# A change to a kernel

A Trainium2 kernel in raw Bass for eight cores. Each change is traced through the code before it is run; then its result is given, and at the end why.

## The inputs

From the reference program:

~~~python
D_MODEL = 1024
BATCH = 8
SEQ = 2048
DEPTH = 2
CHUNK = 64
N_MIXERS = 2
N_LAYERS_A = (DEPTH + 1) // 2
N_LAYERS_B = DEPTH // 2
RMS_EPS = 1e-6
GLA_HEADS = 4
KEY_DIM = D_MODEL // 2
VALUE_DIM = D_MODEL
HEAD_K = KEY_DIM // GLA_HEADS
HEAD_V = VALUE_DIM // GLA_HEADS
GATE_RANK = 16
GATE_NORMALIZER = 16.0
PROJ_A = 2 * KEY_DIM + 2 * VALUE_DIM + GATE_RANK
SPLITS_A = (KEY_DIM, 2 * KEY_DIM, 2 * KEY_DIM + VALUE_DIM, 2 * KEY_DIM + 2 * VALUE_DIM)
CONV_DIM = D_MODEL
CONV_WIDTH = 3
D_FF = 2816
FFN_CONV_WIDTH = 3
kernel_name = 'hybrid_gla_shortconv_convffn_trunk'
def setup_inputs(seed: int = 0) -> dict:
    key = jax.random.key(seed)
    ks = jax.random.split(key, 20)
    nrm = jax.random.normal
    f32 = jnp.float32
    d = D_MODEL
    return {
        'x': nrm(ks[0], (BATCH, SEQ, d), f32),
        'a_norm': 1.0 + 0.05 * nrm(ks[1], (N_LAYERS_A, d), f32),
        'a_w_in': nrm(ks[2], (N_LAYERS_A, d, PROJ_A), f32) * d ** -0.5,
        'a_w_gate_up': nrm(ks[3], (N_LAYERS_A, GATE_RANK, KEY_DIM), f32) * GATE_RANK ** -0.5,
        'a_b_gate': 0.1 * nrm(ks[4], (N_LAYERS_A, KEY_DIM), f32),
        'a_gn': 1.0 + 0.05 * nrm(ks[5], (N_LAYERS_A, VALUE_DIM), f32),
        'a_w_out': nrm(ks[6], (N_LAYERS_A, VALUE_DIM, d), f32) * VALUE_DIM ** -0.5,
        'b_norm': 1.0 + 0.05 * nrm(ks[7], (N_LAYERS_B, d), f32),
        'b_w_in': nrm(ks[8], (N_LAYERS_B, d, 3 * CONV_DIM), f32) * d ** -0.5,
        'b_conv': nrm(ks[9], (N_LAYERS_B, CONV_WIDTH, CONV_DIM), f32) * CONV_WIDTH ** -0.5,
        'b_w_out': nrm(ks[10], (N_LAYERS_B, CONV_DIM, d), f32) * CONV_DIM ** -0.5,
        'f_norm': 1.0 + 0.05 * nrm(ks[11], (DEPTH, d), f32),
        'f_w_up': nrm(ks[12], (DEPTH, d, 2 * D_FF), f32) * d ** -0.5,
        'f_conv': nrm(ks[13], (DEPTH, FFN_CONV_WIDTH, D_FF), f32) * FFN_CONV_WIDTH ** -0.5,
        'f_w_down': nrm(ks[14], (DEPTH, D_FF, d), f32) * D_FF ** -0.5,
        'final_norm': 1.0 + 0.05 * nrm(ks[15], (d,), f32),
    }
~~~

## The kernel

This version passes the check below. Parts that the changes do not touch are left out, as marked.

~~~python
from contextlib import ExitStack
import numpy as np
import concourse.bass as bass
import concourse.mybir as mybir
from concourse.bass_utils import run_bass_kernel_spmd
F32 = mybir.dt.float32
BF16 = mybir.dt.bfloat16
AF = mybir.ActivationFunctionType
ALU = mybir.AluOpType
D = 1024
T = 2048
NCORES = 8
KC = 8
DFF = 2816
NJ = 22
EPS = 1e-6
HEADS = 4
DK = 128
DV = 256
CH = 64
PROJ_A = 3088
NSLOT = 16
VC = {}
_c = 0
for _name, _n in [("a_gn", 8), ("b_conv0", 8), ("b_conv1", 8), ("b_conv2", 8),
                  ("f_conv00", 22), ("f_conv01", 22), ("f_conv02", 22),
                  ("f_conv10", 22), ("f_conv11", 22), ("f_conv12", 22)]:
    VC[_name] = _c
    _c += _n
NV = _c
NCONST = 128 + 128 + 2
GNORM = {"a_norm": 0, "f_norm0": 1, "b_norm": 2, "f_norm1": 3, "final_norm": 4}
NTT = T // 128
class Tok:
    __slots__ = ("sem", "val")
    def __init__(self, sem, val):
        self.sem = sem
        self.val = val
class Buf:
    __slots__ = ("name", "w", "r")
    def __init__(self, name=""):
        self.name = name
        self.w = None
        self.r = {}
class Q:
    def __init__(self, nc, eng, name, is_pe=False):
        self.eng = eng
        self.sem = nc.alloc_semaphore("q_" + name)
        self.n = 0
        self.seen = {}
        self.is_pe = is_pe
        self.name = name
    def wait(self, tok):
        if tok is None:
            return
        if self.seen.get(tok.sem, 0) >= tok.val:
            return
        self.eng.wait_ge(tok.sem, tok.val)
        self.seen[tok.sem] = tok.val
    def deps(self, reads, writes):
        for b in reads:
            self.wait(b.w)
        for b in writes:
            if b.w is not None and not (self.is_pe and b.w.sem is self.sem):
                self.wait(b.w)
            for s, t in b.r.items():
                if s is self.sem:
                    continue
                self.wait(t)
    def done(self, ins, reads, writes):
        self.n += 1
        ins.then_inc(self.sem, 1)
        tok = Tok(self.sem, self.n)
        for b in reads:
            b.r[self.sem] = tok
        for b in writes:
            b.w = tok
            b.r = {}
        return tok
    def op(self, reads, writes, fn):
        self.deps(reads, writes)
        return self.done(fn(), reads, writes)
class DmaQ:
    def __init__(self, nc, eng, name, nsem):
        self.eng = eng
        self.sems = [nc.alloc_semaphore("d_%s%d" % (name, i)) for i in range(nsem)]
        self.cnt = [0] * nsem
        self.i = 0
        self.seen = {}
    def wait(self, tok):
        if tok is None:
            return
        if self.seen.get(tok.sem, 0) >= tok.val:
            return
        self.eng.wait_ge(tok.sem, tok.val)
        self.seen[tok.sem] = tok.val
    def dma(self, out, in_, reads, writes, extra_waits=()):
# ... lines 98 to 101 left out
        for b in writes:
            self.wait(b.w)
            for t in b.r.values():
                self.wait(t)
        k = self.i % len(self.sems)
        self.i += 1
        self.cnt[k] += 16
# ... lines 109 to 118 left out
    def __init__(self, ap, buf, slots):
        self.ap = ap
        self.buf = buf
        self.slots = slots
class Ring:
    def __init__(self, nc, dq, nslot):
        self.nc = nc
        self.dq = dq
        self.nslot = nslot
        self.t = nc.alloc_sbuf_tensor("wring", [128, nslot * 1024], BF16)
        self.bufs = [Buf("ring%d" % i) for i in range(nslot)]
        self.head = 0
    def align(self):
        half = self.nslot // 2
        if self.head % half:
            self.head = (self.head // half + 1) * half
        if self.head >= self.nslot:
            self.head = 0
    def load(self, src, nparts, shape_free):
        nel = int(np.prod(shape_free))
        ns = (nel + 1023) // 1024
        assert ns <= self.nslot
        if self.head + ns > self.nslot:
            self.head = 0
        s0 = self.head
        self.head += ns
        slots = self.bufs[s0:s0 + ns]
        flat = self.t[0:nparts, s0 * 1024: s0 * 1024 + nel]
        if len(shape_free) == 2:
            dst = flat.rearrange("p (a b) -> p a b", b=shape_free[1])
        else:
            dst = flat
        self.dq.dma(dst, src, [], slots)
        return WBlock(dst, slots, slots)
class Prog:
    def __init__(self):
        nc = bass.Bass("TRN2", target_bir_lowering=False)
        self.nc = nc
        dt = nc.dram_tensor
        self.x = dt("x", [T, D], F32, kind="ExternalInput").ap()
        self.vecs_d = dt("vecs", [128, NV], F32, kind="ExternalInput").ap()
        self.consts_d = dt("consts", [128, NCONST], F32, kind="ExternalInput").ap()
        self.gam_d = dt("gam", [5, D], F32, kind="ExternalInput").ap()
        self.a_w_in = dt("a_w_in", [D, PROJ_A], F32, kind="ExternalInput").ap()
        self.a_wgu = dt("a_wgu", [17, 512], F32, kind="ExternalInput").ap()
        self.a_w_out = dt("a_w_out", [D, D], F32, kind="ExternalInput").ap()
        self.b_w_in = dt("b_w_in", [D, 3 * D], F32, kind="ExternalInput").ap()
        self.b_w_out = dt("b_w_out", [D, D], F32, kind="ExternalInput").ap()
        self.f_w_up = dt("f_w_up", [2, D, 2 * DFF], F32, kind="ExternalInput").ap()
        self.f_w_down = dt("f_w_down", [2, DFF, D], F32, kind="ExternalInput").ap()
        self.out = dt("out", [T, D], F32, kind="ExternalOutput").ap()
        self.pe = Q(nc, nc.tensor, "pe", is_pe=True)
        self.act = Q(nc, nc.scalar, "act")
        self.dve = Q(nc, nc.vector, "dve")
        self.gp = Q(nc, nc.gpsimd, "gp")
        self.sp = DmaQ(nc, nc.sync, "sp", 24)
        self.spo = DmaQ(nc, nc.sync, "spo", NTT)
        self.pool = DmaQ(nc, nc.gpsimd, "pool", NSLOT)
        self.ring = Ring(nc, self.pool, NSLOT)
        self.X = nc.alloc_sbuf_tensor("X", [128, NTT, D], F32)
        self.bX = [[Buf("X%d_%d" % (i, n)) for n in range(2)] for i in range(NTT)]
        self.vecs = nc.alloc_sbuf_tensor("vecs_sb", [128, NV], F32)
        self.consts = nc.alloc_sbuf_tensor("consts_sb", [128, NCONST], F32)
        self.identb = nc.alloc_sbuf_tensor("identb", [128, 128], BF16)
        self.onesV = nc.alloc_sbuf_tensor("onesV", [128, 128], BF16)
        self.bconst = Buf("const")
        self.cst = nc.alloc_sbuf_tensor("cst", [128, 2], F32)
        self.GB = [nc.alloc_sbuf_tensor("gamma%d" % i, [128, D], F32) for i in range(2)]
        self.bGB = [Buf("gb0"), Buf("gb1")]
        self.SS = nc.alloc_sbuf_tensor("ss", [128, 2], F32)
        self.RST = nc.alloc_sbuf_tensor("rst", [128, 2], F32)
        self.SQJ = nc.alloc_sbuf_tensor("sqj", [128, D], BF16)
        self.XTM = [nc.alloc_sbuf_tensor("xtm%d" % i, [128, D], BF16) for i in range(2)]
        self.bSS = [Buf("ss0"), Buf("ss1")]
        self.bRST = [Buf("rst0"), Buf("rst1")]
        self.bSQJ = Buf("sqj")
        self.bXTM = [Buf("xtm0"), Buf("xtm1")]
        self.nnorm = 0
        self.PS = nc.alloc_psum_tensor("PS", [128, 8, 512], F32)
        self.bPS = [Buf("ps%d" % i) for i in range(8)]
        self.bank_age = list(range(8))
        self.bank_clock = 8
        self.bank_set = tuple(range(8))
        self.ident = self.consts[:, 0:128]
        self.M1 = self.consts[:, 128:256]
        self.M2 = self.consts[:, 256:258]
        self.build()
    def sbt(self, name, shape, dtype):
        self._uid = self._uid + 1
        return self.nc.sbuf_tensor("%s_u%d" % (name, self._uid), shape, dtype)
    _uid = 0
    def bank(self, n=1):
        best = min(self.bank_set[::n], key=lambda b: max(self.bank_age[b:b + n]))
        for b in range(best, best + n):
            self.bank_age[b] = self.bank_clock
            self.bank_clock += 1
        return best
    def vcol(self, name, j=0):
        c = VC[name] + j
        return self.vecs[:, c:c + 1]
    def barrier(self):
        qs = [self.pe, self.act, self.dve]
        for q in qs:
            for p in qs + [self.gp]:
                if p is not q and p.n > 0:
                    q.wait(Tok(p.sem, p.n))
    def evac_alt(self, idx):
        return self.act if idx % 2 == 0 else self.dve
    def copy_on(self, q, out, in_, reads, writes):
        if q is self.act:
            return q.op(reads, writes, lambda: self.nc.scalar.copy(out, in_))
        return q.op(reads, writes, lambda: self.nc.vector.tensor_copy(out, in_))
    def load_gamma(self, name):
        g = GNORM[name] % 2
        self.sp.dma(self.GB[g][:], self.gam_d[GNORM[name]:GNORM[name] + 1, :].to_broadcast([128, D]),
                    [], [self.bGB[g]])
    def build(self):
        nc = self.nc
        xv = self.x.rearrange("(i p) d -> i p d", p=128)
        self.sp.dma(self.consts[:], self.consts_d, [], [self.bconst])
        self.sp.dma(self.vecs[:], self.vecs_d, [], [self.bconst])
        self.load_gamma("a_norm")
        for i in range(NTT):
            self.sp.dma(self.X[:, i, :], xv[i], [], self.bX[i])
        self.load_gamma("f_norm0")
        self.dve.op([], [self.bconst], lambda: nc.vector.memset(self.onesV[:], 1.0 / DV))
        self.dve.op([], [self.bconst], lambda: nc.vector.memset(self.cst[:, 0:1], EPS))
        self.dve.op([], [self.bconst], lambda: nc.vector.memset(self.cst[:, 1:2], 1.0))
        self.dve.op([self.bconst], [self.bconst], lambda: nc.vector.tensor_copy(self.identb[:], self.ident))
        self.gla()
        with ExitStack() as eso:
            self.XN = eso.enter_context(self.sbt("xn_shared", [128, KC, T], BF16))
            self.bXN = [Buf("xn") for _ in range(NTT)]
            self.out_toks = []
            for i in range(NTT):
                self.norm_tile("f_norm0", i, self.XN, self.bXN, i)
            self.load_gamma("b_norm")
            self.ffn(0, lambda i: self.norm_tile("b_norm", i, self.XN, self.bXN, i))
            self.load_gamma("f_norm1")
            self.sconv(lambda i: self.norm_tile("f_norm1", i, self.XN, self.bXN, i))
            self.load_gamma("final_norm")
            self.ffn(1, self.final_tile)
            for t in self.out_toks:
                self.sp.wait(t)
            for t in self.out_toks[-1:]:
                self.pe.wait(t)
    def rstd_tile(self, i):
        nc = self.nc
        s = self.nnorm % 2
        self.nnorm += 1
        self.act.op(self.bX[i], [self.bSQJ, self.bSS[s]], lambda: nc.scalar.activation(
            self.SQJ[:], self.X[:, i, :], AF.Square, accum_out=self.SS[:, s:s + 1]))
        self.act.op([self.bSS[s], self.bconst], [self.bRST[s]], lambda: nc.scalar.activation(
            self.RST[:, s:s + 1], self.SS[:, s:s + 1], AF.Ln, bias=self.cst[:, 0:1], scale=1.0 / D))
        self.act.op([self.bRST[s]], [self.bRST[s]], lambda: nc.scalar.activation(
            self.RST[:, s:s + 1], self.RST[:, s:s + 1], AF.Exp, scale=-0.5))
        return s
    def norm_tile(self, gname, i, XN, bXN, t):
        nc = self.nc
        g = GNORM[gname] % 2
        s = self.rstd_tile(i)
        self.dve.op(self.bX[i] + [self.bRST[s], self.bGB[g]], [self.bXTM[s]], lambda: nc.vector.scalar_tensor_tensor(
            self.XTM[s][:], self.X[:, i, :], self.RST[:, s:s + 1], self.GB[g][:], ALU.mult, ALU.mult))
        b = self.bank()
        pt = self.PS[:, b, :].bitcast(BF16).rearrange("p (k t) -> p k t", t=128)
        def tr():
            ins = None
            for kc in range(KC):
                ins = nc.tensor.transpose(pt[:, kc, :], self.XTM[s][:, kc * 128:(kc + 1) * 128], self.identb[:])
            return ins
        self.pe.op([self.bXTM[s], self.bconst], [self.bPS[b]], tr)
        self.copy_on(self.act, XN[:, :, t * 128:(t + 1) * 128], pt, [self.bPS[b]], [bXN[t]])
    def final_tile(self, i):
        nc = self.nc
        g = GNORM["final_norm"] % 2
        s = self.rstd_tile(i)
        ov = self.out.rearrange("(i p) d -> i p d", p=128)
        self.dve.op(self.bX[i] + [self.bRST[s], self.bGB[g]], self.bX[i], lambda: nc.vector.scalar_tensor_tensor(
            self.X[:, i, :], self.X[:, i, :], self.RST[:, s:s + 1], self.GB[g][:], ALU.mult, ALU.mult))
        self.out_toks.append(self.spo.dma(ov[i], self.X[:, i, :], self.bX[i], []))
    def rstd_from_psum(self, out, ps, bps, bout):
        nc = self.nc
        self.act.op(bps + [self.bconst], [bout],
                    lambda: nc.scalar.activation(out, ps, AF.Ln, bias=self.cst[:, 0:1]))
        self.act.op([bout], [bout], lambda: nc.scalar.activation(out, out, AF.Exp, scale=-0.5))
    def proj_tile(self, Y, by, w, nk, i, yi):
        nc = self.nc
        rd = list(by)
        for k in range(nk):
            rd += w[k].buf
        for n in range(2):
            b = self.bank()
            def mmd():
                ins = None
                for k in range(nk):
                    ins = nc.tensor.matmul(self.PS[:, b, :], Y[:, k, yi * 128:(yi + 1) * 128],
                                           w[k].ap[:, n * 512:(n + 1) * 512],
                                           start=(k == 0), stop=(k == nk - 1))
                return ins
            self.pe.op(rd, [self.bPS[b]], mmd)
            xs = self.X[:, i, n * 512:(n + 1) * 512]
            self.dve.op([self.bPS[b], self.bX[i][n]], [self.bX[i][n]],
                        lambda: nc.vector.tensor_tensor(xs, xs, self.PS[:, b, :], ALU.add))
    def ffn(self, l, next_tile):
        nc = self.nc
        groups = [(0, 8), (8, 7), (15, 7)]
        GMAX = 8
        with ExitStack() as es:
            XN = self.XN
            bXN = self.bXN
            H = es.enter_context(self.sbt("ffn_h", [128, GMAX, T], BF16))
            bH = [[Buf("h%d_%d" % (j, t)) for t in range(2)] for j in range(GMAX)]
            Gb = [es.enter_context(self.sbt("ffn_g%d" % i, [128, 2 + 1024], F32)) for i in range(2)]
            A = [es.enter_context(self.sbt("ffn_a%d" % i, [128, 1024], F32)) for i in range(2)]
            HAL = es.enter_context(self.sbt("ffn_hal", [128, 4, 2], F32))
            bHAL = [Buf("hal") for _ in range(4)]
            bG = [Buf("g0"), Buf("g1")]
            bA = [Buf("a0"), Buf("a1")]
            wup = self.f_w_up[l].rearrange("(kc p) c -> p kc c", p=128)
            wdn = self.f_w_down[l].rearrange("(j p) c -> j p c", p=128)
            cw = lambda tap, j: self.vcol("f_conv%d%d" % (l, tap), j)
            unit = 0
            for (g0, gn) in groups:
                jj = 0
                while jj < gn:
                    nb = min(4, gn - jj)
                    j0 = g0 + jj
                    self.ring.align()
                    wg = self.ring.load(wup[:, :, j0 * 128:(j0 + nb) * 128], 128, [KC, nb * 128])
                    wu = self.ring.load(wup[:, :, DFF + j0 * 128:DFF + (j0 + nb) * 128], 128, [KC, nb * 128])
                    for hh in range(2):
                        for jb in range(nb):
                            j = j0 + jb
                            s = unit % 2
                            unit += 1
                            pb = self.bank(2)
                            pu = self.bank(2)
                            def mm(w, bank0):
                                ins = None
                                for kc in range(KC):
                                    for t in range(2):
                                        ins = nc.tensor.matmul(
                                            self.PS[:, bank0 + t, :], w.ap[:, kc, jb * 128:(jb + 1) * 128],
                                            XN[:, kc, (hh * 2 + t) * 512:(hh * 2 + t + 1) * 512],
                                            start=(kc == 0), stop=(kc == KC - 1))
                                return ins
                            rxn = bXN[hh * 8:hh * 8 + 8]
                            psg = self.PS[:, pb:pb + 2, :]
                            psu = self.PS[:, pu:pu + 2, :]
                            bg = [self.bPS[pb], self.bPS[pb + 1]]
                            bu = [self.bPS[pu], self.bPS[pu + 1]]
                            self.pe.op(rxn + wg.buf, bg, lambda: mm(wg, pb))
                            self.pe.op(rxn + wu.buf, bu, lambda: mm(wu, pu))
                            self.act.op(bg, [bA[s]], lambda: nc.scalar.activation(
                                A[s][:], psg, AF.Copy, scale=cw(2, j)))
                            self.act.op(bg, [bG[s]], lambda: nc.scalar.copy(Gb[s][:, 2:2 + 1024], psg))
                            if hh == 0:
                                self.dve.op([], [bG[s]], lambda: nc.vector.memset(Gb[s][:, 0:2], 0.0))
                                self.act.op([bG[s]], [bHAL[jb]], lambda: nc.scalar.copy(
                                    HAL[:, jb, :], Gb[s][:, 1024:1026]))
                            else:
                                self.act.op([bHAL[jb]], [bG[s]], lambda: nc.scalar.copy(
                                    Gb[s][:, 0:2], HAL[:, jb, :]))
                            self.dve.op([bG[s], bA[s]], [bA[s]], lambda: nc.vector.scalar_tensor_tensor(
                                A[s][:], Gb[s][:, 1:1025], cw(1, j), A[s][:], ALU.mult, ALU.add))
                            self.dve.op([bG[s], bA[s]], [bA[s]], lambda: nc.vector.scalar_tensor_tensor(
                                A[s][:], Gb[s][:, 0:1024], cw(0, j), A[s][:], ALU.mult, ALU.add))
                            self.act.op([bA[s]], [bA[s]], lambda: nc.scalar.activation(A[s][:], A[s][:], AF.Silu))
                            self.dve.op([bA[s]] + bu, [bH[jj + jb][hh]], lambda: nc.vector.tensor_tensor(
                                H[:, jj + jb, hh * 1024:(hh + 1) * 1024], A[s][:], psu, ALU.mult))
                    jj += nb
                self.ring.align()
                wd = [self.ring.load(wdn[g0 + k], 128, [D]) for k in range(gn)]
                last = g0 == groups[-1][0]
                for i in range(NTT):
                    self.proj_tile(H, [bH[k][i // 8] for k in range(gn)], wd, gn, i, i)
                    if last and i >= 1:
                        next_tile(i - 1)
                if last:
                    next_tile(NTT - 1)
    def sconv(self, next_tile):
        nc = self.nc
        with ExitStack() as es:
            XN = self.XN
            bXN = self.bXN
            Y = es.enter_context(self.sbt("sc_y", [128, KC, T], BF16))
            bY = [[Buf("y%d_%d" % (j, t)) for t in range(4)] for j in range(KC)]
            Cs = [es.enter_context(self.sbt("sc_c%d" % i, [128, 512], F32)) for i in range(2)]
            Zb = [es.enter_context(self.sbt("sc_z%d" % i, [128, 2 + 512], F32)) for i in range(2)]
            A = [es.enter_context(self.sbt("sc_a%d" % i, [128, 512], F32)) for i in range(2)]
            Bs = [es.enter_context(self.sbt("sc_b%d" % i, [128, 512], F32)) for i in range(2)]
            bB = [Buf("b0"), Buf("b1")]
            bC = [Buf("c0"), Buf("c1")]
            bZ = [Buf("z0"), Buf("z1")]
            bA = [Buf("a0"), Buf("a1")]
            win = self.b_w_in.rearrange("(kc p) c -> p kc c", p=128)
            wout = self.b_w_out.rearrange("(j p) c -> j p c", p=128)
            cw = lambda tap, j: self.vcol("b_conv%d" % tap, j)
            NB = 2
            for j0 in range(0, KC, NB):
                self.ring.align()
                ws = [self.ring.load(win[:, :, sg * D + j0 * 128: sg * D + (j0 + NB) * 128], 128, [KC, NB * 128])
                      for sg in range(3)]
                for jb in range(NB):
                    j = j0 + jb
                    for tt in range(4):
                        s = tt % 2
                        pb = [self.bank() for _ in range(3)]
                        def mm(w, bank):
                            ins = None
                            for kc in range(KC):
                                ins = nc.tensor.matmul(self.PS[:, bank, :], w.ap[:, kc, jb * 128:(jb + 1) * 128],
                                                       XN[:, kc, tt * 512:(tt + 1) * 512],
                                                       start=(kc == 0), stop=(kc == KC - 1))
                            return ins
                        for sg in range(3):
                            self.pe.op(bXN[tt * 4:tt * 4 + 4] + ws[sg].buf, [self.bPS[pb[sg]]],
                                       lambda: mm(ws[sg], pb[sg]))
                        self.act.op([self.bPS[pb[1]]], [bC[s]], lambda: nc.scalar.copy(Cs[s][:], self.PS[:, pb[1], :]))
                        self.act.op([self.bPS[pb[0]]], [bB[s]], lambda: nc.scalar.copy(Bs[s][:], self.PS[:, pb[0], :]))
                        if tt == 0:
                            self.dve.op([], [bZ[s]], lambda: nc.vector.memset(Zb[s][:, 0:2], 0.0))
                        else:
                            self.act.op([bZ[1 - s]], [bZ[s]], lambda: nc.scalar.copy(
                                Zb[s][:, 0:2], Zb[1 - s][:, 512:514]))
                        self.dve.op([bC[s], self.bPS[pb[2]]], [bZ[s]], lambda: nc.vector.tensor_tensor(
                            Zb[s][:, 2:514], Cs[s][:], self.PS[:, pb[2], :], ALU.mult))
                        self.act.op([bZ[s]], [bA[s]], lambda: nc.scalar.activation(
                            A[s][:], Zb[s][:, 2:514], AF.Copy, scale=cw(2, j)))
                        self.dve.op([bZ[s], bA[s]], [bA[s]], lambda: nc.vector.scalar_tensor_tensor(
                            A[s][:], Zb[s][:, 1:513], cw(1, j), A[s][:], ALU.mult, ALU.add))
                        self.dve.op([bZ[s], bA[s]], [bA[s]], lambda: nc.vector.scalar_tensor_tensor(
                            A[s][:], Zb[s][:, 0:512], cw(0, j), A[s][:], ALU.mult, ALU.add))
                        self.dve.op([bA[s], bB[s]], [bY[j][tt]], lambda: nc.vector.tensor_tensor(
                            Y[:, j, tt * 512:(tt + 1) * 512], A[s][:], Bs[s][:], ALU.mult))
            self.ring.align()
            wo = [self.ring.load(wout[kc], 128, [D]) for kc in range(KC)]
            for i in range(NTT):
                self.proj_tile(Y, [bY[k][i // 4] for k in range(KC)], wo, KC, i, i)
                if i >= 1:
                    next_tile(i - 1)
            next_tile(NTT - 1)
    def gla(self):
        nc = self.nc
        PS = self.PS
        bPS = self.bPS
        win = self.a_w_in.rearrange("(kc p) c -> p kc c", p=128)
        wout = self.a_w_out.rearrange("(j p) c -> j p c", p=128)
        nextbank = self.bank
        with ExitStack() as es:
            S = [es.enter_context(self.sbt("gl_s%d" % i, [128, HEADS, DV], F32)) for i in range(2)]
            bS = [[Buf("s") for _ in range(HEADS)] for _ in range(2)]
            WGU = es.enter_context(self.sbt("gl_wgu", [32, 512], BF16))
            bWGU = Buf("wgu")
            self.dve.op([], [bWGU], lambda: nc.vector.memset(WGU[:], 0.0))
            self.pool.dma(WGU[0:17, :], self.a_wgu, [], [bWGU])
            self.dve.op([], bS[1], lambda: nc.vector.memset(S[1][:], 0.0))
            for hf in range(2):
                with ExitStack() as esh:
                    QT = esh.enter_context(self.sbt("gl_qt", [128, HEADS, 1024], BF16))
                    bQT = [[Buf("qt") for _ in range(2)] for _ in range(HEADS)]
                    GL = esh.enter_context(self.sbt("gl_gl", [32, 1024], BF16))
                    bGL = Buf("gl")
                    KD = esh.enter_context(self.sbt("gl_kd", [128, 8, 512], BF16))
                    bKD = [Buf("kd") for _ in range(8)]
                    V = esh.enter_context(self.sbt("gl_v", [128, 8, 1024], BF16))
                    bV = [Buf("v") for _ in range(8)]
                    SR = esh.enter_context(self.sbt("gl_sr", [128, KC, 1024], BF16))
                    bSR = [[Buf("sr") for _ in range(2)] for _ in range(KC)]
                    DEC = esh.enter_context(self.sbt("gl_dec", [128, HEADS, 16], F32))
                    bDEC = [Buf("dec") for _ in range(8)]
                    with ExitStack() as esa:
                        XN = esa.enter_context(self.sbt("gl_xn", [128, KC, 1024], BF16))
                        bXN = [Buf("xn") for _ in range(8)]
                        SPt = [esa.enter_context(self.sbt("gl_sp%d" % i, [128, 512], F32)) for i in range(2)]
                        E = [esa.enter_context(self.sbt("gl_e%d" % i, [128, 512], F32)) for i in range(2)]
                        bSP = [Buf("sp0"), Buf("sp1")]
                        bE = [Buf("e0"), Buf("e1")]
                        for i in range(8):
                            self.norm_tile("a_norm", hf * 8 + i, XN, bXN, i)
                        self.dve.op([], [bGL], lambda: nc.vector.memset(GL[:], 0.0))
                        self.dve.op([], [bGL], lambda: nc.vector.memset(GL[0:17, :], 1.0))
                        self.ring.align()
                        wgl = self.ring.load(win[:, :, 3072:3088], 128, [KC, 16])
                        for tt in range(2):
                            b = nextbank()
                            def mmg():
                                ins = None
                                for kc in range(KC):
                                    ins = nc.tensor.matmul(PS[0:16, b, :], wgl.ap[:, kc, :],
                                                           XN[:, kc, tt * 512:(tt + 1) * 512],
                                                           start=(kc == 0), stop=(kc == KC - 1))
                                return ins
                            self.pe.op(bXN[tt * 4:tt * 4 + 4] + wgl.buf, [bPS[b]], mmg)
                            self.act.op([bPS[b]], [bGL], lambda: nc.scalar.copy(
                                GL[0:16, tt * 512:(tt + 1) * 512], PS[0:16, b, :]))
                        wq = self.ring.load(win[:, :, 0:512], 128, [KC, 512])
                        for j in range(HEADS):
                            for tt in range(2):
                                b = nextbank()
                                def mmq():
                                    ins = None
                                    for kc in range(KC):
                                        ins = nc.tensor.matmul(PS[:, b, :], wq.ap[:, kc, j * 128:(j + 1) * 128],
                                                               XN[:, kc, tt * 512:(tt + 1) * 512],
                                                               start=(kc == 0), stop=(kc == KC - 1))
                                    return ins
                                self.pe.op(bXN[tt * 4:tt * 4 + 4] + wq.buf, [bPS[b]], mmq)
                                self.act.op([bPS[b]], [bQT[j][tt]], lambda: nc.scalar.activation(
                                    QT[:, j, tt * 512:(tt + 1) * 512], PS[:, b, :], AF.Copy, scale=float(DK) ** -0.5))
                        self.ring.align()
                        wk = self.ring.load(win[:, :, 512:1024], 128, [KC, 512])
                        def gate_pre(i):
                            s = i % 2
                            b1 = nextbank()
                            self.pe.op([bGL, bWGU], [bPS[b1]], lambda: nc.tensor.matmul(
                                PS[:, b1, :], GL[:, i * 128:(i + 1) * 128], WGU[:, :], start=True, stop=True))
                            self.act.op([bPS[b1]], [bSP[s]], lambda: nc.scalar.activation(
                                SPt[s][:], PS[:, b1, :], AF.Exp, scale=-1.0))
                            self.act.op([bSP[s], self.bconst], [bSP[s]], lambda: nc.scalar.activation(
                                SPt[s][:], SPt[s][:], AF.Ln, bias=self.cst[:, 1:2]))
                        gate_pre(0)
                        for i in range(8):
# ... lines 542 to 545 left out
                            def mmk():
                                ins = None
                                for kc in range(KC):
                                    ins = nc.tensor.matmul(PS[:, b4, :], XN[:, kc, i * 128:(i + 1) * 128], wk.ap[:, kc, :],
                                                           start=(kc == 0), stop=(kc == KC - 1))
                                return ins
                            self.pe.op([bXN[i]] + wk.buf, [bPS[b4]], mmk)
                            b2 = nextbank()
                            self.pe.op([bSP[s], self.bconst], [bPS[b2]], lambda: nc.tensor.matmul(
                                PS[:, b2, :], self.M1, SPt[s][:], start=True, stop=True))
                            b3 = nextbank()
                            def mmt():
                                ins = None
                                for h in range(HEADS):
                                    ins = nc.tensor.matmul(PS[:, b3, h * 2:h * 2 + 2], SPt[s][:, h * 128:(h + 1) * 128],
                                                           self.M2, start=True, stop=True)
                                return ins
                            self.pe.op([bSP[s], self.bconst], [bPS[b3]], mmt)
                            self.act.op([bPS[b2]], [bE[s]], lambda: nc.scalar.activation(E[s][:], PS[:, b2, :], AF.Exp))
                            self.act.op([bPS[b3]], [bDEC[i]], lambda: nc.scalar.activation(
                                DEC[:, :, 2 * i:2 * i + 2],
                                PS[:, b3, 0:8].rearrange("p (h c) -> p h c", c=2), AF.Exp))
# ... lines 568 to 570 left out
                        for vb in range(2):
                            wv = self.ring.load(win[:, :, 1024 + vb * 512:1024 + (vb + 1) * 512], 128, [KC, 512])
                            for i in range(8):
                                b = nextbank()
                                def mmv():
                                    ins = None
                                    for kc in range(KC):
                                        ins = nc.tensor.matmul(PS[:, b, :], XN[:, kc, i * 128:(i + 1) * 128],
                                                               wv.ap[:, kc, :], start=(kc == 0), stop=(kc == KC - 1))
                                    return ins
                                self.pe.op([bXN[i]] + wv.buf, [bPS[b]], mmv)
                                self.copy_on(self.evac_alt(i), V[:, i, vb * 512:(vb + 1) * 512], PS[:, b, :],
                                             [bPS[b]], [bV[i]])
                        self.ring.align()
                        for rb in range(2):
                            wr = self.ring.load(win[:, :, 2048 + rb * 512:2048 + (rb + 1) * 512], 128, [KC, 512])
                            for jb in range(4):
                                j = rb * 4 + jb
                                for tt in range(2):
                                    b = nextbank()
                                    def mmr():
                                        ins = None
                                        for kc in range(KC):
                                            ins = nc.tensor.matmul(PS[:, b, :], wr.ap[:, kc, jb * 128:(jb + 1) * 128],
                                                                   XN[:, kc, tt * 512:(tt + 1) * 512],
                                                                   start=(kc == 0), stop=(kc == KC - 1))
                                        return ins
                                    self.pe.op(bXN[tt * 4:tt * 4 + 4] + wr.buf, [bPS[b]], mmr)
                                    self.act.op([bPS[b]], [bSR[j][tt]], lambda: nc.scalar.activation(
                                        SR[:, j, tt * 512:(tt + 1) * 512], PS[:, b, :], AF.Silu))
                    self.barrier()
                    with ExitStack() as esb:
                        TQ = 4
                        TW = TQ * CH
                        SB = [esb.enter_context(self.sbt("gl_sb%d" % i, [128, HEADS, DV], BF16)) for i in range(2)]
                        bSB = [Buf("sb0"), Buf("sb1")]
                        OT2 = [esb.enter_context(self.sbt("gl_ot%d" % i, [128, KC, TW], F32)) for i in range(2)]
                        OSQ2 = [esb.enter_context(self.sbt("gl_osq", [128, KC, TW], BF16))] * 2
                        RS = esb.enter_context(self.sbt("gl_rs", [128, HEADS, TW], F32))
                        OF2 = [esb.enter_context(self.sbt("gl_of%d" % i, [128, KC, TW], BF16)) for i in range(2)]
                        bTMP = [Buf("tmp0"), Buf("tmp1")]
                        bOF2 = [[Buf("of") for _ in range(KC)] for _ in range(2)]
# ... lines 613 to 619 left out
                            def mmu():
                                ins = None
                                for h in range(HEADS):
                                    ins = nc.tensor.matmul(
                                        PS[:, su + h // 2, (h % 2) * 256:(h % 2 + 1) * 256],
                                        KD[part:part + 64, i, h * 128:(h + 1) * 128],
                                        V[part:part + 64, i, h * 256:(h + 1) * 256], start=True, stop=True)
                                return ins
                            self.pe.op([bKD[i], bV[i]], [bPS[su], bPS[su + 1]], mmu)
                        def emit_state(c):
                            i = c // 2
                            su = (c % 2) * 2
                            sn = (hf * 16 + c) % 2
                            so = 1 - sn
                            for h in range(HEADS):
                                self.dve.op([bS[so][h], bDEC[i], bPS[su + h // 2]], [bS[sn][h]],
                                            lambda: nc.vector.scalar_tensor_tensor(
                                                S[sn][:, h, :], S[so][:, h, :], DEC[:, h, c:c + 1],
                                                PS[:, su + h // 2, (h % 2) * 256:(h % 2 + 1) * 256],
                                                ALU.mult, ALU.add))
                            self.act.op(bS[sn], [bSB[c % 2]], lambda: nc.scalar.copy(SB[c % 2][:], S[sn][:]))
                        def emit_o(c):
                            tq = c // TQ
                            cl = c % TQ
                            bo = 4 + c % 2
                            def mmo():
                                ins = None
                                for j in range(KC):
                                    h, hv = j // 2, j % 2
                                    ins = nc.tensor.matmul(PS[:, bo, j * 64:(j + 1) * 64],
                                                           SB[c % 2][:, h, hv * 128:(hv + 1) * 128],
                                                           QT[:, h, c * 64:(c + 1) * 64], start=True, stop=True)
                                return ins
                            self.pe.op([bSB[c % 2]] + [bQT[h][c // 8] for h in range(HEADS)], [bPS[bo]], mmo)
                            pso = PS[:, bo, :].rearrange("p (j l) -> p j l", l=64)
                            self.act.op([bPS[bo]], [bOT2[tq % 2][cl]], lambda: nc.scalar.copy(
                                OT2[tq % 2][:, :, cl * 64:(cl + 1) * 64], pso))
                            self.act.op([bPS[bo]], [bOSQ2[tq % 2][cl]], lambda: nc.scalar.activation(
                                OSQ2[tq % 2][:, :, cl * 64:(cl + 1) * 64], pso, AF.Square))
                        def emit_post(tq):
                            ot, osq, of = OT2[tq % 2], OSQ2[tq % 2], OF2[tq % 2]
# ... lines 661 to 663 left out
                                def mmn():
                                    nc.tensor.matmul(PS[:, bn, 0:TW], self.onesV[:], osq[:, 2 * h, :], start=True, stop=False)
                                    return nc.tensor.matmul(PS[:, bn, 0:TW], self.onesV[:], osq[:, 2 * h + 1, :],
                                                            start=False, stop=True)
# ... lines 668 to 677 left out
                            for ti in range(2):
                                def grp(ti=ti):
                                    self.proj_tile(of, bof, wo, KC, hf * 8 + tq * 2 + ti, ti)
                                groups.append(grp)
                            return groups
                        self.bank_set = (6, 7)
# ... lines 684 to 689 left out
                        for c in range(16):
# ... lines 691 to 695 left out
                            if pending and c % 2 == 1:
                                pending.pop(0)()
                            if c % TQ == TQ - 1:
                                while pending:
                                    pending.pop(0)()
                                pending = emit_post(c // TQ)
                        while pending:
                            pending.pop(0)()
                        self.bank_set = tuple(range(8))
                    self.barrier()
def _chunkcols(v):
    v = np.asarray(v, dtype=np.float32)
    return np.ascontiguousarray(v.reshape(-1, 128).T)
def make_consts():
    c = np.zeros((128, NCONST), dtype=np.float32)
    c[:, 0:128] = np.eye(128, dtype=np.float32)
    lp = np.arange(128)[:, None]
    l = np.arange(128)[None, :]
    c[:, 128:256] = np.where((lp > l) & (lp // CH == l // CH), -1.0 / 16.0, 0.0)
    c[:, 256:258] = np.where(lp // CH == np.arange(2)[None, :], -1.0 / 16.0, 0.0)
    return c
def make_in_maps(inp, ncores=NCORES):
    vec = np.zeros((128, NV), dtype=np.float32)
    def put(name, v):
        a = _chunkcols(v)
        vec[:, VC[name]:VC[name] + a.shape[1]] = a
# ... lines 722 to 729 left out
    gam = np.ascontiguousarray(np.stack([np.asarray(v, dtype=np.float32) for v in (
        inp["a_norm"][0], inp["f_norm"][0], inp["b_norm"][0], inp["f_norm"][1], inp["final_norm"])]))
    shared = {
        "gam": gam,
# ... lines 734 to 745 left out
    for c in range(ncores):
        m = dict(shared)
        m["x"] = np.ascontiguousarray(x[c])
        maps.append(m)
    return maps
_PROG_CACHE = {}
def get_prog():
    if "p" not in _PROG_CACHE:
        _PROG_CACHE["p"] = Prog()
    return _PROG_CACHE["p"]
def kernel(**inputs):
    prog = get_prog()
    in_maps = make_in_maps(inputs)
    res = run_bass_kernel_spmd(prog.nc, in_maps, core_ids=list(range(NCORES)))
    return np.stack([np.asarray(r["out"], dtype=np.float32) for r in res.results], axis=0)
~~~

## The check

Each version is built for the chip and then run in the instruction-level simulator with its race detector on. The run must end, and the outputs must be finite and agree with the reference within bounds. A version can fail by a data race, a semaphore race, a deadlock, NaN or inf, wrong values, a read of memory that it has not written, or a refusal by the build. The simulator fills memory that was never written with NaN and refuses most reads of bytes that still belong to an earlier tile.

## Change 1, to the kernel above

~~~diff
--- before.py
+++ after.py
@@ -31,6 +31,7 @@
 NCONST = 128 + 128 + 2
 GNORM = {"a_norm": 0, "f_norm0": 1, "b_norm": 2, "f_norm1": 3, "final_norm": 4}
 NTT = T // 128
+NXTM = 4
 class Tok:
     __slots__ = ("sem", "val")
     def __init__(self, sem, val):
@@ -185,14 +186,13 @@
         self.cst = nc.alloc_sbuf_tensor("cst", [128, 2], F32)
         self.GB = [nc.alloc_sbuf_tensor("gamma%d" % i, [128, D], F32) for i in range(2)]
         self.bGB = [Buf("gb0"), Buf("gb1")]
-        self.SS = nc.alloc_sbuf_tensor("ss", [128, 2], F32)
-        self.RST = nc.alloc_sbuf_tensor("rst", [128, 2], F32)
-        self.SQJ = nc.alloc_sbuf_tensor("sqj", [128, D], BF16)
-        self.XTM = [nc.alloc_sbuf_tensor("xtm%d" % i, [128, D], BF16) for i in range(2)]
-        self.bSS = [Buf("ss0"), Buf("ss1")]
-        self.bRST = [Buf("rst0"), Buf("rst1")]
-        self.bSQJ = Buf("sqj")
-        self.bXTM = [Buf("xtm0"), Buf("xtm1")]
+        self.SS = nc.alloc_sbuf_tensor("ss", [128, NXTM], F32)
+        self.RST = nc.alloc_sbuf_tensor("rst", [128, NXTM], F32)
+        self.XTM = [nc.alloc_sbuf_tensor("xtm%d" % i, [128, D], BF16) for i in range(NXTM)]
+        self.bSS = [Buf("ss") for _ in range(NXTM)]
+        self.bRST = [Buf("rst") for _ in range(NXTM)]
+        self.bXTM = [Buf("xtm") for _ in range(NXTM)]
+        self.turns = []
         self.nnorm = 0
         self.PS = nc.alloc_psum_tensor("PS", [128, 8, 512], F32)
         self.bPS = [Buf("ps%d" % i) for i in range(8)]
@@ -250,24 +250,28 @@
             self.XN = eso.enter_context(self.sbt("xn_shared", [128, KC, T], BF16))
             self.bXN = [Buf("xn") for _ in range(NTT)]
             self.out_toks = []
-            for i in range(NTT):
+            self.norm_tile("f_norm0", 0, self.XN, self.bXN, 0)
+            self.norm_tile("f_norm0", 1, self.XN, self.bXN, 1)
+            for i in range(2, 9):
                 self.norm_tile("f_norm0", i, self.XN, self.bXN, i)
+                self.turn(2)
+            left = [lambda i=i: self.norm_tile("f_norm0", i, self.XN, self.bXN, i) for i in range(9, NTT)]
             self.load_gamma("b_norm")
-            self.ffn(0, lambda i: self.norm_tile("b_norm", i, self.XN, self.bXN, i))
+            self.ffn(0, left, lambda i: self.norm_tile("b_norm", i, self.XN, self.bXN, i))
             self.load_gamma("f_norm1")
             self.sconv(lambda i: self.norm_tile("f_norm1", i, self.XN, self.bXN, i))
             self.load_gamma("final_norm")
-            self.ffn(1, self.final_tile)
+            self.ffn(1, [], self.final_tile)
             for t in self.out_toks:
                 self.sp.wait(t)
             for t in self.out_toks[-1:]:
                 self.pe.wait(t)
     def rstd_tile(self, i):
         nc = self.nc
-        s = self.nnorm % 2
+        s = self.nnorm % NXTM
         self.nnorm += 1
-        self.act.op(self.bX[i], [self.bSQJ, self.bSS[s]], lambda: nc.scalar.activation(
-            self.SQJ[:], self.X[:, i, :], AF.Square, accum_out=self.SS[:, s:s + 1]))
+        self.act.op(self.bX[i], [self.bXTM[s], self.bSS[s]], lambda: nc.scalar.activation(
+            self.XTM[s][:], self.X[:, i, :], AF.Square, accum_out=self.SS[:, s:s + 1]))
         self.act.op([self.bSS[s], self.bconst], [self.bRST[s]], lambda: nc.scalar.activation(
             self.RST[:, s:s + 1], self.SS[:, s:s + 1], AF.Ln, bias=self.cst[:, 0:1], scale=1.0 / D))
         self.act.op([self.bRST[s]], [self.bRST[s]], lambda: nc.scalar.activation(
@@ -276,9 +280,16 @@
     def norm_tile(self, gname, i, XN, bXN, t):
         nc = self.nc
         g = GNORM[gname] % 2
+        assert len(self.turns) < NXTM
         s = self.rstd_tile(i)
         self.dve.op(self.bX[i] + [self.bRST[s], self.bGB[g]], [self.bXTM[s]], lambda: nc.vector.scalar_tensor_tensor(
             self.XTM[s][:], self.X[:, i, :], self.RST[:, s:s + 1], self.GB[g][:], ALU.mult, ALU.mult))
+        self.turns.append((s, XN, bXN, t))
+    def turn(self, keep=0):
+        while len(self.turns) > keep:
+            self.turn_one(*self.turns.pop(0))
+    def turn_one(self, s, XN, bXN, t):
+        nc = self.nc
         b = self.bank()
         pt = self.PS[:, b, :].bitcast(BF16).rearrange("p (k t) -> p k t", t=128)
         def tr():
@@ -319,7 +330,7 @@
             xs = self.X[:, i, n * 512:(n + 1) * 512]
             self.dve.op([self.bPS[b], self.bX[i][n]], [self.bX[i][n]],
                         lambda: nc.vector.tensor_tensor(xs, xs, self.PS[:, b, :], ALU.add))
-    def ffn(self, l, next_tile):
+    def ffn(self, l, left, next_tile):
         nc = self.nc
         groups = [(0, 8), (8, 7), (15, 7)]
         GMAX = 8
@@ -351,6 +362,11 @@
                             j = j0 + jb
                             s = unit % 2
                             unit += 1
+                            if hh == 1:
+                                while left:
+                                    left.pop(0)()
+                                    self.turn(2)
+                                self.turn()
                             pb = self.bank(2)
                             pu = self.bank(2)
                             def mm(w, bank0):
@@ -386,6 +402,12 @@
                             self.act.op([bA[s]], [bA[s]], lambda: nc.scalar.activation(A[s][:], A[s][:], AF.Silu))
                             self.dve.op([bA[s]] + bu, [bH[jj + jb][hh]], lambda: nc.vector.tensor_tensor(
                                 H[:, jj + jb, hh * 1024:(hh + 1) * 1024], A[s][:], psu, ALU.mult))
+                            for _ in range(2):
+                                if left:
+                                    left.pop(0)()
+                                    self.turn(2)
+                            if not left:
+                                self.turn(1 if jb == 0 else 0)
                     jj += nb
                 self.ring.align()
                 wd = [self.ring.load(wdn[g0 + k], 128, [D]) for k in range(gn)]
@@ -394,6 +416,7 @@
                     self.proj_tile(H, [bH[k][i // 8] for k in range(gn)], wd, gn, i, i)
                     if last and i >= 1:
                         next_tile(i - 1)
+                        self.turn(2)
                 if last:
                     next_tile(NTT - 1)
     def sconv(self, next_tile):
@@ -432,8 +455,12 @@
                                                        start=(kc == 0), stop=(kc == KC - 1))
                             return ins
                         for sg in range(3):
+                            if tt == 3:
+                                self.turn()
                             self.pe.op(bXN[tt * 4:tt * 4 + 4] + ws[sg].buf, [self.bPS[pb[sg]]],
                                        lambda: mm(ws[sg], pb[sg]))
+                        if tt >= 1:
+                            self.turn(max(0, len(self.turns) - 2))
                         self.act.op([self.bPS[pb[1]]], [bC[s]], lambda: nc.scalar.copy(Cs[s][:], self.PS[:, pb[1], :]))
                         self.act.op([self.bPS[pb[0]]], [bB[s]], lambda: nc.scalar.copy(Bs[s][:], self.PS[:, pb[0], :]))
                         if tt == 0:
@@ -457,6 +484,7 @@
                 self.proj_tile(Y, [bY[k][i // 4] for k in range(KC)], wo, KC, i, i)
                 if i >= 1:
                     next_tile(i - 1)
+                    self.turn(2)
             next_tile(NTT - 1)
     def gla(self):
         nc = self.nc
@@ -477,8 +505,6 @@
                 with ExitStack() as esh:
                     QT = esh.enter_context(self.sbt("gl_qt", [128, HEADS, 1024], BF16))
                     bQT = [[Buf("qt") for _ in range(2)] for _ in range(HEADS)]
-                    GL = esh.enter_context(self.sbt("gl_gl", [32, 1024], BF16))
-                    bGL = Buf("gl")
                     KD = esh.enter_context(self.sbt("gl_kd", [128, 8, 512], BF16))
                     bKD = [Buf("kd") for _ in range(8)]
                     V = esh.enter_context(self.sbt("gl_v", [128, 8, 1024], BF16))
@@ -492,10 +518,14 @@
                         bXN = [Buf("xn") for _ in range(8)]
                         SPt = [esa.enter_context(self.sbt("gl_sp%d" % i, [128, 512], F32)) for i in range(2)]
                         E = [esa.enter_context(self.sbt("gl_e%d" % i, [128, 512], F32)) for i in range(2)]
+                        GL = esa.enter_context(self.sbt("gl_gl", [32, 1024], BF16))
+                        bGL = Buf("gl")
                         bSP = [Buf("sp0"), Buf("sp1")]
                         bE = [Buf("e0"), Buf("e1")]
                         for i in range(8):
                             self.norm_tile("a_norm", hf * 8 + i, XN, bXN, i)
+                            self.turn(2)
+                        self.turn()
                         self.dve.op([], [bGL], lambda: nc.vector.memset(GL[:], 0.0))
                         self.dve.op([], [bGL], lambda: nc.vector.memset(GL[0:17, :], 1.0))
                         self.ring.align()
~~~

### Trace

1. The diff in order.
- `NXTM = 4` is new. `SS` and `RST` grow from 2 to 4 columns, `XTM` from 2 to 4 tensors, `SQJ` goes, and the list `turns` appears.
- `build`: norms of tiles 0 to 8 run before `ffn(0)` with `turn(2)` after tiles 2 to 8; tiles 9 to 15 go into `left`.
- `rstd_tile`: slot modulo 4; the Square result lands in `XTM[s]`.
- `norm_tile`: stops after the DVE write and appends `(s, XN, bXN, t)`; `turn_one` does the bank, transposes and copy.
- `ffn`: new `left` argument; draining at `hh == 1` before the matmuls; up to two `left` items after each unit; `turn(2)` in the down projection.
- `sconv`: `turn()` at `tt == 3`, a partial turn for `tt >= 1`, `turn(2)` in its projection.
- `gla`: `GL` moves from `esh` to `esa`; the norm loop gets `turn(2)`, then `turn()`.

2. Space. Phase B of `gla` is the tight point. Permanent tensors: X 65536, ring 32768, gamma 8192, XTM 8192, vecs 656, consts 1032, identb and onesV 512, cst 8, SS and RST 32, giving 116928. `esh` plus S and WGU: 8192 + 1024 + 8192 + 8192 + 16384 + 16384 + 256 = 58624. Printed `esb` tensors: 4096 + 16384 + 4096 + 4096 + 8192 = 36864. Total 212416, against about 208 KiB. The old sum had XTM 4096, SQJ 2048, GL 2048 and 16 bytes less of SS and RST, giving 212400. Growth is 16 bytes, and about 400 at most remain over the printed tensors. Phase A is 116928 + 58624 + 16384 + 8192 + 2048 = 202176. Space is not the problem.

3. `XTM[s]` as Square output. ACT writes bf16 to SBUF, as it did with `SQJ`. The op lists `bXTM[s]` as a write, so `deps` waits for the old PE reader of the slot. DVE then lists `bXTM[s]` as a write and waits on ACT's token. Can a slot be overwritten with its transpose still pending? Pending entries before a norm are at most 2 in the loops, or 3 where the assertion `len(self.turns) < NXTM` still permits one. Entries are consecutive slots, so the fourth slot is free. That closes.

4. `GL` in `esa`. Its writers are the two memsets and the copies to rows 0 to 15, and its reader is `gate_pre`, called within `esa`. Both phase ends carry `self.barrier()`, which orders PE, ACT and DVE before the bytes are reused. The hidden phase B lines cannot be checked for a use of `GL`.

5. `gla` norm loop. Pushes of tiles 0 to 7 with `turn(2)` leave 6 and 7, and the following `turn()` empties the list before `mmg` reads `bXN`. Every tile is written before its first read.

6. `build`, run by hand. Tiles 0 and 1 give two pending entries. Tile 2 makes three, so `turn(2)` pops tile 0. Tile 5 pops tile 3. Tile 8, the last, pops tile 6. Nine pushes and seven pops leave tiles 7 and 8 in `turns`. `load_gamma("b_norm")` writes slot 0 while the `left` norms read slot 1, so gamma is safe.

7. Does anything pop tile 7 before the first `ffn(0)` matmul? The first unit has `hh = 0`, `jb = 0`. The new block before the banks is guarded by `if hh == 1:` and is skipped. Then come `self.bank(2)` twice and `rxn = bXN[hh * 8:hh * 8 + 8]`, which is tiles 0 to 7. `mm(wg, pb)` with `t = 1` reads `XN[:, kc, 512:1024]`, which includes columns 896 to 1023, tile 7's own. `self.pe.op(rxn + wg.buf, ...)` calls `self.wait(b.w)`; `bXN[7].w` is `None`, and `wait` returns at once. `mm(wu, pu)` reads the same columns.

8. Who writes those columns first? The only writer of `xn_shared` is the `copy_on` inside `turn_one`. For tile 7 it is reached after the unit, where `left.pop(0)()` pushes tile 9 and `turn(2)` pops tile 7. In PE program order that transpose follows both matmul groups. The copy also waits on the matmuls' read token in `bXN[7].r`, so it cannot come early on any schedule. It is an ordered write after the read, not a race.

9. What do the bytes hold? `xn_shared` is entered after `gla` has left its stack, and columns 896 to 1023 of chunk `kc` sit at offsets 4096·kc + 1792 to 2047. If the space is reused in stack order, these fall in former `S`, `QT`, `KD` and later tensors. They are another tensor's data; under other placement they are never written. Earlier accesses by PE, ACT and DVE are fenced by `self.barrier()`, which argues against a race being reported first.

10. Remaining units of `ffn(0)`. Unit 1 comes after tiles 7 and 8 are turned, so it reads valid data. At `hh == 1` the loop empties `left`, then `turn()` empties the list, so tiles 8 to 15 are ready. Only unit 0 is affected, both its gate and up products.

11. `sconv`. The `ffn(0)` projection ends with 13, 14, 15 pending. `tt = 0`, 1 and 2 read tiles 0 to 11, all turned. After `tt = 1` the count becomes 3 → 2 left for argument 1: `len - 2 = 1`, so two are popped; `tt = 2` pops the last. Tiles 12 to 15 are in place for `tt = 3`. The extra bank taken while three `pb` banks are live is the oldest of eight, not one of them.

12. `ffn(1)`. Tiles 13 to 15 are pending; the `hh = 0` units read 0 to 7, and the turns after the first units and at `hh == 1` finish the rest. `final_tile` appends nothing, so `turn(2)` there is idle.

13. Weighing. Slots, space, gamma and the later phases close. The certain fault is in steps 6 to 8: the first gate matmul group of `ffn(0)` reads tile 7's columns before any write, on every schedule. The forecast is a refused read of bytes that are unwritten or belong to an earlier tensor, ahead of any NaN or wrong output.

Verdict before the run: it reads memory that it has not written, or goes out of bounds (chance of passing: 3 in 100).

### Result

The version read memory that it had not written, or went out of bounds.

~~~text
RuntimeError: Attempt to read data for sbuf tensor xn_shared_u42 (id: 62) accessed memory that's potentially conflicting with
  - gl_s0_u1 (line 497, 
~~~

## Trying a fix

Steps 6 to 8 found it. The message names `xn_shared_u42`, the tensor read, and `gl_s0_u1`, declared at line 497, whose bytes tile 7's columns still hold; it is cut after that. A repair must turn tile 7 before `ffn(0)`; tile 8 may wait.

~~~diff
--- before.py
+++ after.py
@@ -256,4 +256,5 @@
                 self.norm_tile("f_norm0", i, self.XN, self.bXN, i)
                 self.turn(2)
+            self.turn(1)
             left = [lambda i=i: self.norm_tile("f_norm0", i, self.XN, self.bXN, i) for i in range(9, NTT)]
             self.load_gamma("b_norm")
~~~

`turn(1)` pops tile 7 and leaves tile 8, so the `hh == 0` units find tiles 0 to 7 written and the PE waits on `bXN[7].w`. After unit 0 the list holds 8, 9, 10 and `turn(2)` pops 8, so it never exceeds three entries. Space is unchanged. `sconv` and `ffn(1)` start with 13 to 15 pending and turn them before they are read. The left-out lines remain the main risk, and it is small. Chance of passing: 93 in 100.

The patched version passed the check.

The pass confirms that turning tile 7 before `ffn(0)` closes the refused read, in the simulator only, as the patched version was not run on a chip. `turn(1)` cures the fault: unit 0 now waits for that tile's copy. It gives up only the deferral of tile 7 behind unit 0's matmuls and tile 9's norm; tile 8 and the `left` items stay deferred. The turn did not have to come before the call of `ffn(0)`, as the try says: any place before unit 0's first matmul would do. No other printed consumer comes before its turn.

## Why change 1 failed

The rule is the check's: it refuses most reads of bytes that still belong to an earlier tensor, and this matmul's read is one of them. Before the change, `norm_tile` transposed and copied each tile at once, and all `NTT` tiles were done before `ffn(0)`, so each `bXN` had a writer to wait for. A chip would be harmed too: by the code nothing writes tile 7 before the read, so the product uses stale bytes.

The trace in hindsight. The forecast before the first run was right, and steps 6 to 8 decided it. Step 9 left the placement open; the message settles it as another tensor's bytes, not never-written ones.

Step 10 is false in "At `hh == 1` the loop empties `left`". `left` has seven items and the four `hh == 0` units offer eight pops, so the fourth unit takes the last one and its `turn(0)` empties `turns`. The drain at `hh == 1` finds nothing, in the patched version as well, and tiles 8 to 15 are ready all the same.

Step 12 makes the same slip for `ffn(1)`: `turn(1)` after the unit `jb == 0` and `turn(0)` after `jb == 1` already empty the list, so nothing is left for `hh == 1`. Step 11 writes "2 left" after `tt = 1`, where two entries are popped and one is left; its conclusion holds. Step 2 totals only printed tensors, and step 4 leaves hidden uses of `GL` open; the patched version's pass shows no fault from either.

To carry over. When a change defers the write of a tile into a queue with a kept remainder, count pushes and pops up to the first consumer and compare what remains with the tiles it reads; here a `Buf` with no writer gives no wait at all.
